# A change to a kernel

A Trainium2 kernel in raw Bass. Each change is traced through the code before it is run; then its result is given, and at the end why.

## The inputs

From the reference program:

~~~python
D_MODEL = 1024
BATCH = 1
SEQ = 2048
DEPTH = 1
D_MIX = D_MODEL
HG_HEADS = 4
HG_DK = 64
HG_DV = 64
HG_WIDTH = HG_HEADS * HG_DV
HG_CHUNK = 64
POOL_WINDOWS = (2, 4, 8, 16)
POOL_GROUPS = len(POOL_WINDOWS)
POOL_GDIM = 64
POOL_WIDTH = POOL_GROUPS * POOL_GDIM
ATT_HEADS = 8
ATT_KV_HEADS = 2
ATT_HDIM = 64
ATT_WIDTH = ATT_HEADS * ATT_HDIM
WINDOW = 128
ATT_BLOCK = WINDOW
D_FF = 2816
CONV_WIDTH = 3
EPS = 1e-6
IN_COLS = (HG_HEADS * HG_DK, HG_HEADS * HG_DK, HG_WIDTH, HG_WIDTH, POOL_WIDTH,
           ATT_WIDTH, ATT_KV_HEADS * ATT_HDIM, ATT_KV_HEADS * ATT_HDIM)
IN_SPLITS = tuple(int(s) for s in np.cumsum(IN_COLS)[:-1])
D_IN = sum(IN_COLS)
kernel_name = 'hymba_style_hybrid_block'
_drawn_inputs = setup_inputs
def setup_inputs(seed: int = 0) -> dict:
    key = jax.random.key(seed)
    ks = jax.random.split(key, 20)
    def nrm(k, shape, scale):
        return jax.random.normal(k, shape, jnp.float32) * scale
    return {
        'x': nrm(ks[0], (BATCH, SEQ, D_MODEL), 1.0),
        'c': nrm(ks[1], (BATCH, D_MODEL), 1.0),
        'w_ada': nrm(ks[2], (DEPTH, D_MODEL, 6 * D_MODEL), D_MODEL ** -0.5),
        'b_ada': nrm(ks[3], (DEPTH, 6 * D_MODEL), 0.01),
        'g_pre_mix': 1.0 + nrm(ks[4], (DEPTH, D_MODEL), 0.1),
        'g_post_mix': 1.0 + nrm(ks[5], (DEPTH, D_MODEL), 0.1),
        'w_in': nrm(ks[6], (DEPTH, D_MODEL, D_IN), D_MODEL ** -0.5),
        'hg_lb_logits': nrm(ks[7], (DEPTH, HG_HEADS * HG_DK), 1.0),
        'hg_norm': 1.0 + nrm(ks[8], (DEPTH, HG_DV), 0.1),
        'pool_w': nrm(ks[9], (DEPTH, POOL_GROUPS, POOL_GDIM, POOL_GDIM), POOL_GDIM ** -0.5),
        'pool_scale': 1.0 + nrm(ks[10], (DEPTH, POOL_WIDTH), 0.1),
        'attn_sinks': nrm(ks[11], (DEPTH, ATT_HEADS), 1.0),
        'w_out': nrm(ks[12], (DEPTH, D_MIX, D_MODEL), D_MIX ** -0.5),
        'g_pre_ffn': 1.0 + nrm(ks[13], (DEPTH, D_MODEL), 0.1),
        'g_post_ffn': 1.0 + nrm(ks[14], (DEPTH, D_MODEL), 0.1),
        'w_up': nrm(ks[15], (DEPTH, D_MODEL, 2 * D_FF), D_MODEL ** -0.5),
        'conv_w': nrm(ks[16], (DEPTH, CONV_WIDTH, 2 * D_FF), CONV_WIDTH ** -0.5),
        'conv_b': nrm(ks[17], (DEPTH, 2 * D_FF), 0.01),
        'w_down': nrm(ks[18], (DEPTH, D_FF, D_MODEL), D_FF ** -0.5),
    }
def setup_inputs(seed=0):
    import zlib
    import numpy as np
    out = dict(_drawn_inputs(seed))
    spreads = {}
    factors = {'b_ada': 3.644, 'attn_sinks': 8.0, 'conv_b': 8.0}
    for name, (base, spread) in spreads.items():
        noise = np.random.default_rng([zlib.crc32(name.encode()), seed]).standard_normal(out[name].shape)
        drawn = base * np.exp(spread * noise) if base else spread * noise
        out[name] = jnp.asarray(drawn.astype(out[name].dtype))
    for name, factor in factors.items():
        out[name] = (out[name] * factor).astype(out[name].dtype)
    return out
~~~

## The kernel

This version passes the check below. Parts that the changes do not touch are left out, as marked.

~~~python
import concourse.bass as bass
from concourse import mybir
from contextlib import ExitStack
P = 128
D = 1024
S = 2048
BT = 512
NB = S // BT
TT = BT // P
KD = D // P
DIN = 2048
FF = 2816
# ... lines 13 to 25 left out
U_IN, U_OUT = 16, 8
OFF_OUT = U_IN
OUT_K = ((4, 5), (6, 7), (0, 1), (2, 3))
NS = (2, 2, 2, 2, 3)
NF = len(NS)
LG = NF - 1
ST0 = tuple(sum(NS[:f]) for f in range(NF))
STEPS = sum(NS)
# ... lines 34 to 43 left out
DN_K = ((0, 1), (2,), (3, 4), (5,))
class Plan:
    def __init__(self, per_group):
        self.up, self.down, n = {}, {}, U_IN + U_OUT
        for f in range(NF):
            for i in range(NS[f]):
                for u in range(4):
                    self.up[f, i, u], n = n, n + 1
# ... lines 52 to 54 left out
        self.down[LG] = n
        self.units = n + 8
        self.up_of = {n: key for key, n in self.up.items()}
        self.dn_of = {self.down[f] + q: (f, q) for f in range(LG) for q in range(per_group)}
    def width(self, n):
        return 512 * len(DN_K[(n - self.down[LG]) % 4]) if n >= self.down[LG] else 1024
FIRST, REST = Plan(4), Plan(7)
assert FIRST.units % RING == 0
def row_of(n):
    if n < U_IN + U_OUT:
        return n
    if n in FIRST.up_of:
        return REST.up[FIRST.up_of[n]]
# ... lines 68 to 70 left out
    return REST.down[LG] + n - FIRST.down[LG]
def kept(n):
    return sum(row_of(m) is not None for m in range(n % RING, n + 1, RING))
def pair_of(n):
    if n in FIRST.up_of:
        f, i, u = FIRST.up_of[n]
        return (U_IN + U_OUT) // 2 + 2 * (ST0[f] + i) + u // 2, u % 2
    if n >= FIRST.down[LG]:
        v = n - FIRST.down[LG]
        return (U_IN + U_OUT) // 2 + 2 * STEPS + v // 2, v % 2
# ... lines 81 to 92 left out
def before(b):
    if not b:
        return 0, 0, 0
    return FIRST.units + (b - 1) * REST.units, Y_ADDS0 + (b - 1) * Y_ADDS, 6 * LG + (b - 1) * 7 * LG
Y_SUMS0 = (LG - 1) * 8
Y_ADDS0 = Y_SUMS0 + 8
Y_SUMS = 2 * len(ADDS) + (LG - 1) * 14
# ... lines 100 to 103 left out
        return ("y_copied", 4 * q + t + 1) if f == 0 else ("y_added", (f - 1) * 8 + 4 * q + t + 1)
    if f == 0:
        return ("y_copied", b * 8 + (2 * COPIES.index(q) + t + 1)) if q in COPIES else ("y_added", y0 + 2 * ADDS.index(q) + t + 1)
    return "y_added", y0 + (2 * len(ADDS) + (f - 1) * 14 + 2 * q + t + 1)
def final(b, t, n):
    return evac(b, LG - 1, FINAL[t // 2 * 2, n], t % 2) if b else evac(b, LG - 1, n, t)
E_IN = U_IN
EVACS = E_IN + 4 * STEPS
G_BANKS = (4, 7, 4, 7)
ADA_SETS = 6 * D // 512
ADA_PRE = 4
ADA_AFTER = {1: 4, 3: 5, 5: 6, 6: 7, 7: 8, 8: 9, 9: 10, 10: 11}
ADA_SLOT = ((0, 1), (2, 3), (4, 5), (6, 7), (0, 1), (2, 3), (8, 0), (1, 3), (8, 0), (1, 3), (7, 9), (0, 1))
ADA_BANK = 3
ADA_FIRST = (0, 2, 1, 3)
FILL_BANK = 7
FILL = {0: (13, 4, 8), 1: (14, 0, 2), 2: (14, 2, 5), 3: (14, 5, 8), 4: (15, 0, 2), 5: (15, 2, 4), 6: (15, 4, 6), 7: (15, 6, 8)}
def ada_use(e, h):
# ... lines 122 to 128 stand in the diff
    def __call__(self, ins):
        self.n += 1
        ins.then_inc(self.sem, 1)
        self.eng.wait_ge(self.sem, self.base + self.n)
def hymba_block(nc, x, c, w_ada, b_ada, g_pre_mix, g_post_mix, w_in, hg_norm, pool_w, pool_scale,
                attn_sinks, w_out, g_pre_ffn, g_post_ffn, w_up, conv_w, conv_b, w_down, out):
    fp32, f32r, bf16 = mybir.dt.float32, mybir.dt.float32r, mybir.dt.bfloat16
    i32 = mybir.dt.int32
    ALU = mybir.AluOpType
    ACT = mybir.ActivationFunctionType
    AX = mybir.AxisListType.X
    ds = bass.ds
    x_d = x.rearrange("b s d -> (b s) d")
    out_d = out.rearrange("b s d -> (b s) d")
    w_ada_d = w_ada.rearrange("l (k p) n -> p (l k) n", p=P)
    w_in_d = w_in.rearrange("l (k p) n -> p (l k) n", p=P)
    w_out_d = w_out.rearrange("l (k p) n -> p (l k) n", p=P)
    w_up_d = w_up.rearrange("l (k p) n -> p (l k) n", p=P)
# ... lines 147 to 149 left out
    with ctx:
        def sb(name, shape, dt=fp32, at=ctx):
            return at.enter_context(nc.sbuf_tensor(name, shape, dt))
        def sem(name):
            return ctx.enter_context(nc.semaphore(name))
# ... lines 155 to 239 left out
        wide.close()
        ZR = sb("ZR", [P, 2, 2 * TT, P // 2], fp32, early)
        early.close()
        late = ExitStack()
        SM = sb("SM", [P, 3, 4, WIN], fp32, late)
        PT = sb("PT", [P, 2, 2, 4, P], fp32, late)
        late.close()
        res = ExitStack()
        XR = sb("XR", [P, TT, D], fp32, res)
        res.close()
        mix.close()
        ffn = ExitStack()
        def fb(name, shape, dt=fp32):
            return sb(name, shape, dt, ffn)
        XN_ = fb("XN_place", [P, TT, D])
        pTh = fb("pTh", [P, 2, 7, 256], f32r)
        pTl = fb("pTl", [P, 2, 7, 256], f32r)
        Y = fb("Y", [P, TT, D])
# ... lines 258 to 264 stand in the diff
        sb("PV_place", [P, 2, 16 + BT], fp32, pre)
        AWQK = sb("AWQK", [P, 4, 512], fp32, pre)
        sb("B_A_place", [P, 2 * BT + TT * HH * P], fp32, pre)
        stage = sb("stage", [P, 3, P], fp32, pre)
        PW32 = sb("PW32", [P, 2, 64], fp32, pre)
        sb("VH_rest_place", [P, 512], fp32, pre)
        AWT = sb("AWT", [P, 4, 512], fp32, pre)
        pre.close()
        gk = ExitStack()
        AWG = sb("AWG", [P, 4, 512], fp32, gk)
        AWO = sb("AWO", [P, 4, 512], fp32, gk)
        gk.close()
        by512 = lambda y: y.rearrange("p (k n) -> p k n", n=512)
        AW = (by512(XT[:, 0:2, :].rearrange("p t d -> p (t d)")), by512(XT[:, 2:4, :].rearrange("p t d -> p (t d)")),
              AWA[:], AQ[:], by512(ZB[:].rearrange("p a n -> p (a n)")),
              AWZ[:], AWQK[:], AWT[:], AWG[:], AWO[:])
        DG = lambda i: AWZ[:, (i + 2) % 4, :]
        RB = lambda e: G[:, e % 4 // 2, (e % 2) * 512:(e % 2) * 512 + 512]
        ada_bank = lambda e: ADA_FIRST.index(e) if e < ADA_PRE else ADA_BANK
        ada_turn = lambda e: ADA_FIRST.index(e) if e < ADA_PRE else e
        unit_bank = lambda u, first: FILL_BANK if u >= 12 else u % ADA_BANK if first else u % RING
        ps = ctx.enter_context(nc.psum_tensor("ps", [P, 8, 512], fp32))
        names = """ada0 ada1 ada2 ada3 ada4 ada5 ada6 ada7 ada8 ada9 ada_taken ada_col ident_ready params2 mod_read ab_ready next_loaded next_sq next_r raw0 raw1 w_hi w_lo unit_done ada_mm params const_ready stage_tr stage_taken cact_ready dg_ready
          g_mm g_taken x_loaded out_stored prep_r xn_ready prep_tr t32_ready t32_hi xn_high y_read t32_split acc_taken softplus logk k_ready qk_ready
          b_ready q_softplus q_sub q_exp q_ready bexp qe_ready kdd kdexp kd_ready lev_sub lev_exp z_ready level_mm level_taken
          tok_tr tok_taken dstate_mm state_ready pool_ready pool_mm intra_mm hgo_mm hgo_taken oss_ready or_ready g_softplus g_sub g_exp o_squared o_ready hgt_tr
          k_copied att_hi att_lo p_norm p_norm_a recip vd_ready p_masked s_mm row_max probs es_ready p_tr p_copied pv_mm tile_done half_ready premul fin_r fin_done edges_ready tap_done conv_done gelu_done
# ... lines 292 to 297 stand in the diff
            width = FIRST.width(n)
            hi, lo = (flat3(w(n % RING))[:, 0:width] for w in (wh, wl))
            if n in FIRST.dn_of:
                return XN[:, FIRST.dn_of[n][1], :], hi, lo
            pair, half = pair_of(n)
            if n in FIRST.up_of or n < OFF_OUT:
                return raw[:, pair % 2, :, half * P:half * P + P], wh(n % RING), wl(n % RING)
            return flat3(raw[:, pair % 2, :, :])[:, half * 1024:half * 1024 + width], hi, lo
        def sum_place(n):
            f, q = REST.dn_of[n]
            return XN[:, SUM_AT[q], :], flat3(wh(slot_of(1, n))), flat3(wl(slot_of(1, n)))
        block = ctx.enter_context(nc.Block())
        @block.sync
        def _(sp):
            def rows(dst, p0, src, n):
                sp.dma_start(stage[p0:p0 + n, dst, :], src.rearrange("l (r q) -> (l r) q", q=P)).then_inc(s["params"], 16)
            def load(slot, src, kt):
                sp.dma_start(raw[:, slot, 0:kt, :], src).then_inc(s[f"raw{slot}"], 16)
# ... lines 316 to 374 left out
            def load_quarter(f, r):
                par, half = r % 2, r // 2
                j0 = 2 * ST0[f]
# ... lines 378 to 387 left out
            def store_out(b, last=False):
                for t in range(TT - 1 if last else TT):
                    sp.wait_ge(s["fin_done"], b * 8 + TT + t + 1)
                    sp.dma_start(out_d[ds(b * BT + t * P, P), :], XT[:, t, :]).then_inc(s["out_stored"], 16)
                for h in range(2 if last else 0):
# ... lines 393 to 395 left out
            def first_block():
# ... lines 397 to 447 left out
                def load_last(p):
                    rows_ = 2 * ST0[LG] + 3 * (p % 2)
                    pair, _ = pair_of(FIRST.down[LG] + 2 * p)
                    sp.dma_start(by512(flat3(raw[:, pair % 2, :, :])[:, 0:1536]),
                                 w_down_d[:, rows_:rows_ + 3, (p // 2) * 512:(p // 2) * 512 + 512]).then_inc(s[f"raw{pair % 2}"], 16)
                for n in range(OFF_OUT + U_OUT, FIRST.units):
                    sp.wait_ge(s["w_lo"], n + 1)
                    keep(n)
                    if n in FIRST.up_of:
                        f, i, u = FIRST.up_of[n]
                        k = 2 * (ST0[f] + i) + u // 2 + 2
                        if u % 2:
                            load_up(k) if k < 2 * STEPS else load_last(k - 2 * STEPS)
                        if 0 < f < LG and i == 0 and u == 3:
                            for r in range(4):
                                load_quarter(f, r)
                        if f == LG and i == 0 and u == 2:
                            load_next(0)
                    elif n >= FIRST.down[LG]:
                        p = (n - FIRST.down[LG]) // 2
                        if (n - FIRST.down[LG]) % 2 and p + 2 < 4:
# ... lines 469 to 477 left out
            def later_block(b, last):
# ... lines 479 to 487 left out
                for n in range(OFF_OUT + SLOTS, REST.units):
# ... lines 489 to 491 left out
                    if n in REST.up_of and b == 1:
                        f, i, u = REST.up_of[n]
                        if f < LG and i == 0 and u == 2:
# ... lines 495 to 500 left out
                    if n == REST.up[LG, 0, 2] and not last:
                        if b == 1:
                            sp.wait_ge(s["w_lo"], FIRST.units + 4 * LG)
                        load_next(b)
                for u in range(0 if last else SLOTS):
                    sp.wait_ge(s["unit_done"], ub_ + (REST.units + u - SLOTS + 1))
                    fetch(b + 1, u)
                store_out(b, last)
# ... lines 509 to 514 left out
        def _(pool):
# ... lines 516 to 568 left out
            def differ(f, turn, out_, a, c):
                for r in (a, c):
                    pool.wait_ge(s[f"dq{r}"], 16 * (LG + f + 1))
# ... lines 572 to 574 left out
            for f in range(LG):
# ... lines 576 to 584 left out
        def _(pe):
# ... lines 586 to 624 left out
            def one_block(b, first, last=False):
                plan = FIRST if first else REST
                ub_, eb_, tb = before(b)[0], b * EVACS, b * 20 + 8
                def weights(n):
                    if first:
                        pe.wait_ge(s["w_hi"], n + 1)
                        pe.wait_ge(s["w_lo"], n + 1)
                    elif b == 1 and is_sum(n):
                        f, q = REST.dn_of[n]
                        pe.wait_ge(s["w_hi"], FIRST.units + 4 * f + SUMS.index(q) + 1)
                        pe.wait_ge(s["w_lo"], FIRST.units + 4 * f + SUMS.index(q) + 1)
                    else:
                        pe.wait_ge(s[f"pair{slot_of(b, n)}"], 16 * fetched(b, n))
                def k_tile(slot, k, bank):
                    w = wh(slot)[:, k, :]
                    mm(ps[:, bank, :], w, hTh[:, k, :], start=(k == 0), stop=False)
                    mm(ps[:, bank, :], w, hTl[:, k, :], start=False, stop=False)
                    ins = mm(ps[:, bank, :], wl(slot)[:, k, :], hTh[:, k, :], start=False, stop=(k == KD - 1))
                    if k == KD - 1:
                        ins.then_inc(s["unit_done"], 1)
                def mixed(k, t):
# ... lines 646 to 656 stand in the diff
                            mm(ps[:, 4 * n + t, :], h, flat(wh, j), start=f, stop=False)
                            mm(ps[:, 4 * n + t, :], l, flat(wh, j), start=False, stop=False)
                            ins = mm(ps[:, 4 * n + t, :], h, flat(wl, j), start=False, stop=e)
                        if last and t < TT - 1:
                            ins.then_inc(s["tile_done"], 1)
                    ins.then_inc(s["unit_done"], 1)
                def k_tiles(u, k0, k1, halfway=None):
                    if k0 == 0:
                        weights(u)
                        if u > 12:
                            pe.wait_ge(s["acc_taken"], eb_ + u)
                        elif u == 12:
                            pe.wait_ge(s["level_taken"], b * 13 + 11)
                        elif first and u >= ADA_BANK:
                            pe.wait_ge(s["acc_taken"], u - ADA_BANK + 1)
                        elif not first and u >= RING:
                            pe.wait_ge(s["acc_taken"], eb_ + (u - RING + 1))
                    for k in range(k0, k1):
# ... lines 675 to 775 left out
                def tokens_v():
                    pe.wait_ge(s["acc_taken"], eb_ + 6)
                    token_major((0, 1), [two_tiles(UT, 0, g) for g in range(2)])
                def tokens_va():
                    pe.wait_ge(s["acc_taken"], eb_ + 8)
# ... lines 781 to 784 left out
                def tokens_g():
                    pe.wait_ge(s["acc_taken"], eb_ + 10)
# ... lines 787 to 809 left out
                pe.wait_ge(s["acc_taken"], eb_ + 12)
# ... lines 811 to 881 left out
                for x_ in range(8):
                    if x_ == 2:
                        pe.wait_ge(s["acc_taken"], eb_ + 14)
# ... lines 885 to 891 left out
                def out_unit(u):
# ... lines 893 to 896 left out
                    elif u < 4:
                        pe.wait_ge(s["t32_split"], tb + 2 * (i - 1))
                    product_tm(OFF_OUT + u, u // 4, OUT_K[i], 0, mixed, i == 0, i == 3,
                               None)
                def last_out_units():
                    flat = lambda w, v, j: w(slot_of(b, OFF_OUT + v)).rearrange("p k n -> p (k n)")[:, j * 512:j * 512 + 512]
                    for t in range(TT):
                        for v in (6, 7):
                            if t == 0:
                                weights(OFF_OUT + v)
                            for j, k in enumerate(OUT_K[v % 4]):
                                h, l = mixed(k, t)
                                mm(ps[:, 4 + t, :], h, flat(wh, v, j), start=False, stop=False)
                                mm(ps[:, 4 + t, :], l, flat(wh, v, j), start=False, stop=False)
                                ins = mm(ps[:, 4 + t, :], h, flat(wl, v, j), start=False, stop=(v == 7 and j == 1))
                            if t == TT - 1:
                                ins.then_inc(s["unit_done"], 1)
                            elif v == 7:
# ... lines 915 to 924 left out
                pe.wait_ge(s["acc_taken"], eb_ + E_IN)
# ... lines 926 to 941 left out
                last_out_units()
                def last_tile(k):
                    mm(ps[:, k, 3 * P:4 * P], XT[:, TT - 1, k * P:k * P + P], XN[:, TT - 1, 0:P],
                       start=True, stop=True).then_inc(s["prep_tr"], 1)
                for t in range(TT):
                    pe.wait_ge(s["xn_ready"], b * 8 + 4 + t + 1)
                    for k in range(4):
                        if t == TT - 1:
                            last_tile(k)
                        else:
                            transposed(k, k, (t,))
                    if t == 1:
                        pe.wait_ge(s["y_read"], b + 1)
                        for k in range(4, KD):
                            transposed(k, k, range(2))
                    if t == 2:
                        for k in range(4, KD):
                            transposed(k, k, (t,))
# ... lines 960 to 972 stand in the diff
                        for k in range(KD):
                            k_tile(slot_of(b, n), k, u)
                def first_two_up_units():
                    n = plan.up[0, 0, 0]
                    for k in range(KD + 1):
# ... lines 978 to 984 stand in the diff
                        if k:
                            k_tile(slot_of(b, n + 1), k - 1, 1)
                def up_tile(n, k):
                    slot = slot_of(b, n)
                    mm(ps[:, 0, :], wh(slot)[:, k, :], hTh[:, k, :], start=(k == 0), stop=False)
                    mm(ps[:, 0, :], wl(slot)[:, k, :], hTh[:, k, :], start=False, stop=False)
                    pe.wait_ge(s["t32_split"], tb + (4 + k + 1))
                    ins = mm(ps[:, 0, :], wh(slot)[:, k, :], hTl[:, k, :], start=False, stop=(k == KD - 1))
                    if k == KD - 1:
                        ins.then_inc(s["unit_done"], 1)
                def plain_half(f, half):
                    units = [FIRST.down[f] + 2 * half + par for par in range(2)]
                    for i in range(2):
                        for par, n in enumerate(units):
                            if i == 0:
                                weights(n)
                            pe.wait_ge(s["p_ready"], 2 * (ST0[f] + i) + par + 1)
                            w_hi_, w_lo_ = (flat3(w(n % RING))[:, i * 512:i * 512 + 512] for w in (wh, wl))
                            for t in range(TT):
                                if i == 0 and par == 0:
                                    if half:
                                        name, count = evac(0, f, 0, t)
                                    elif f:
                                        name, count = evac(0, f - 1, 1, t)
                                    else:
                                        name, count = "t32_ready", tb + 12
                                    pe.wait_ge(s[name], count)
                                h, l = hidden(2 * i + par, t)
                                mm(ps[:, 4 + t, :], h, w_hi_, start=(i == 0 and par == 0), stop=False)
                                mm(ps[:, 4 + t, :], l, w_hi_, start=False, stop=False)
                                ins = mm(ps[:, 4 + t, :], h, w_lo_, start=False, stop=(i == 1 and par == 1))
                                if i == 1 and par == 1 and t < TT - 1:
                                    ins.then_inc(s["dn_tile"], 1)
                            if i == 1:
                                ins.then_inc(s["unit_done"], 1)
                def down_unit(f, q):
                    n = REST.down[f] + q
                    weights(n)
                    for t in range(2):
# ... lines 1024 to 1030 stand in the diff
                        tok = slice(t * P, t * P + P)
                        bank = BANK[q] + t
                        for k in range(2):
                            pe.wait_ge(s["p_ready"], b * (2 * STEPS) + (2 * (ST0[f] + k) + (1 if LEFT[q] < 3 else 2)))
                            h, l = pTh[:, k, LEFT[q], tok], pTl[:, k, LEFT[q], tok]
                            w_hi_, w_lo_ = (flat3(w(slot_of(b, n)))[:, k * 512:k * 512 + 512] for w in (wh, wl))
                            mm(ps[:, bank, :], h, w_hi_, start=(k == 0 and q < 3), stop=False, skip_group_check=True)
                            mm(ps[:, bank, :], l, w_hi_, start=False, stop=False, skip_group_check=True)
                            ins = mm(ps[:, bank, :], h, w_lo_, start=False, stop=(k == 1), skip_group_check=True)
                        if t == 0:
                            ins.then_inc(s["dn_tile"], 1)
                    ins.then_inc(s["unit_done"], 1)
                def hidden(k, t):
# ... lines 1044 to 1049 stand in the diff
                            if u == 0:
                                pe.wait_ge(s["xn_ready"], b * 8 + 12)
                                pe.wait_ge(s["y_added"], before(b)[1] + (Y_SUMS0 if first else Y_SUMS))
                            for k in range(4) if u == 0 else (2 * (u - late) + 2, 2 * (u - late) + 3):
# ... lines 1054 to 1065 stand in the diff
                            else:
                                pe.wait_ge(s["t32_ready"], tb + 20)
# ... lines 1068 to 1074 stand in the diff
                        weights(n)
                    for t in range(TT):
                        for i, n in enumerate(units):
                            for j, k in enumerate(DN_K[2 + i]):
                                h, l = hidden(k, t)
                                w_hi_, w_lo_ = (flat3(w(slot_of(b, n)))[:, j * 512:j * 512 + 512] for w in (wh, wl))
                                mm(ps[:, 4 + t, :], h, w_hi_, start=False, stop=False)
                                mm(ps[:, 4 + t, :], l, w_hi_, start=False, stop=False)
                                ins = mm(ps[:, 4 + t, :], h, w_lo_, start=False, stop=(i == 1))
                            if t == TT - 1:
                                ins.then_inc(s["unit_done"], 1)
                            elif i == 1:
                                ins.then_inc(s["tile_done"], 1)
                first_two_up_units()
                up_units(0, 0, (2, 3))
                up_units(0, 1, range(4))
                for f in range(1, NF):
                    up_units(f, 0, (0, 1))
# ... lines 1093 to 1095 left out
                    for i in range(1, NS[f]):
# ... lines 1097 to 1103 left out
        def _(act):
            act.preload_act_table_set("natural_log_exp_and_others")
            def high(n):
                src, hi, _ = split_place(n)
                act.activation(hi, src, ACT.Copy).then_inc(s["w_hi"], 1)
# ... lines 1109 to 1118 left out
            def ada_take(e):
                act.wait_ge(s["ada_mm"], ada_turn(e) + 1)
                act.activation(RB(e), ps[:, ada_bank(e), :], ACT.Copy).then_inc(s["ada_taken"], 1)
# ... lines 1122 to 1149 left out
            def one_block(b, first, last=False):
                plan = FIRST if first else REST
                ub_, eb_, tb = before(b)[0], b * EVACS, b * 20 + 8
# ... lines 1153 to 1165 left out
                def sum_high(n):
# ... lines 1167 to 1174 left out
                    act.activation(hi, src, ACT.Copy).then_inc(s["w_hi"], 1)
                def modulation(u):
                    if first and u in ADA_AFTER:
# ... lines 1178 to 1180 left out
                        act.activation(MOD[:, 16 + 4 * i:20 + 4 * i], ps[:, ADA_BANK, 0:4], ACT.Copy).then_inc(s["mod_read"], 1)
# ... lines 1182 to 1193 left out
                def to32(q, src, scale=None, bias=None):
                    act.wait_ge(s["t32_split"], tb + (q - 1))
                    if scale is None:
                        ins = act.activation(T32[:, q % 2, :], src, ACT.Copy)
                    elif bias is None:
# ... lines 1199 to 1206 left out
                def take(e, dst):
                    act.activation(dst, ps[:, unit_bank(e, first), :], ACT.Copy).then_inc(s["acc_taken"], 1)
# ... lines 1209 to 1216 left out
                act.wait_ge(s["acc_taken"], eb_ + 2)
# ... lines 1218 to 1233 left out
                act.wait_ge(s["acc_taken"], eb_ + 4)
# ... lines 1235 to 1252 left out
                def token_tile(x_, dst):
                    act.wait_ge(s["tok_tr"], b * 7 + x_ + 1)
                    act.activation(dst, ps[:, 6 + x_ % 2, :], ACT.Copy).then_inc(s["tok_taken"], 1)
# ... lines 1256 to 1261 left out
                act.wait_ge(s["acc_taken"], eb_ + 7)
                level_exp(1)
                for kv in range(2):
                    for ph in range(2):
                        act.activation(KT[64 * ph:64 * ph + 64, kv, WIN:], F[64 * kv:64 * kv + 64, 0, :], ACT.Copy)\
# ... lines 1267 to 1294 left out
                def probs_copy(x_):
# ... lines 1296 to 1298 left out
                    act.activation(PT[:, x_ % 2, 1].rearrange("p n q -> p (n q)"), ps[:, 4, :], ACT.Copy)\
# ... lines 1300 to 1306 left out
                def att_high(x_):
                    t, hh = x_ % 4, x_ // 4
                    act.wait_ge(s["pv_mm"], b * 8 + x_ + 1)
                    act.activation(ATT[:, t, 0, 2 * hh:2 * hh + 2, :].rearrange("p j (c q) -> p j c q", c=2),
                                   ps[:, 5:7, 0:128].rearrange("p c (j q) -> p j c q", j=2), ACT.Copy)\
# ... lines 1312 to 1368 left out
                if first:
                    for i in range(4):
# ... lines 1371 to 1373 left out
                        act.activation(G[:, i // 2, (i % 2) * 512:(i % 2) * 512 + 512], ps[:, G_BANKS[i], :], ACT.Copy)\
# ... lines 1375 to 1405 left out
                    prep(1, k)
                for u in (2, 3):
                    refill(OFF_OUT + U_OUT + u)
                def up_step(f, i):
                    st_ = ST0[f] + i
                    m, jb = b * (4 * STEPS) + 4 * st_, b * (2 * STEPS) + 2 * st_
                    def take_up(u):
                        n = plan.up[f, i, u]
                        act.wait_ge(s["unit_done"], ub_ + (n + 1))
                        col = 2 * st_ + (u % 2) + NFF * (u // 2)
                        if jb + u % 2 > 1:
                            act.wait_ge(s["prod_ready"], jb - 1 + u % 2)
                        act.wait_ge(s["edges_ready"], b + 1)
                        for cols, bias in ((slice(2, BT), CW[:, 3, col:col + 1]), (slice(0, 1), EG[:, 0, col:col + 1]),
                                           (slice(1, 2), EG[:, 1, col:col + 1])):
                            ins = act.activation(cv[:, u, cols], ps[:, u, cols], ACT.Identity, scale=CW[:, 2, col:col + 1], bias=bias)
                        ins.then_inc(s["tap_done"], 1)
                        refill(n + RING)
# ... lines 1424 to 1430 stand in the diff
                        down(f - 1)
                    if f == LG and i == 1 and not last:
                        next_squares()
                    take_up(2)
                    gelu(0)
                    take_up(3)
                    gelu(1)
                    if f == LG and i == NS[LG] - 1:
                        act.preload_act_table_set("natural_log_exp_and_others")
                    flat = lambda y: y.rearrange("p a n -> p (a n)")
# ... lines 1441 to 1452 stand in the diff
                        copied = (range(TT) if q % 2 else ()) if first else range(2 if q in COPIES else 0)
                        for t in copied if f == 0 else ():
                            if t == len(copied) - 1:
                                act.wait_ge(s["unit_done"], ub_ + (n + 1))
                            else:
                                act.wait_ge(s["dn_tile"], before(b)[2] + (q // 2 * 3 + t + 1 if first else q + 1))
                            t0, half = (0, q // 2) if first else DEST[q]
                            act.activation(Y[:, t0 + t, half * 512:half * 512 + 512], ps[:, (4 if first else BANK[q]) + t, :],
                                           ACT.Copy).then_inc(s["y_copied"], 1)
                        refill(n + RING)
                        sum_high(n + SLOTS)
                def next_squares():
                    act.wait_ge(s["next_loaded"], b * 16 + 32)
                    act.wait_ge(s["t32_split"], tb + 12)
                    for t in range(TT):
                        act.wait_ge(s["next_sq"], (b + 1) * (TT + 1) + t)
                        next_square(t)
                    act.preload_act_table_set("natural_log_exp_and_others")
                    next_inv_rms((b + 1) * (TT + 1) + TT)
                    act.preload_act_table(ACT.Gelu_apprx_tanh)
                act.preload_act_table(ACT.Gelu_apprx_tanh)
                for f in range(NF):
                    for i in range(NS[f]):
                        up_step(f, i)
                for u in range(4):
                    if u:
                        refill(plan.down[LG] + u + RING)
                    for k in (range(4), (4, 5), (6, 7), ())[u] if not last else ():
                        prep(0, k)
                        if k == 1:
                            refill(plan.down[LG] + RING)
                sums_ = before(b)[1] + (Y_SUMS0 if first else Y_SUMS)
                if last:
                    for t in range(TT):
                        act.wait_ge(s["y_added"], sums_ + t + 1)
                        step(act.activation(cv[:, t, :], Y[:, t, 0:512], ACT.Square, accum_out=oh[:, 0, t:t + 1]))
                    step(act.activation(oh[:, 1, :], oh[:, 0, :], ACT.Identity, scale=1.0 / D, bias=eps[:]))
                    for t in range(TT):
                        act.wait_ge(s["y_added"], sums_ + 4 + t + 1)
                        step(act.activation(cv[:, t, :], Y[:, t, 512:], ACT.Square, accum_out=ss[:, 3, t:t + 1]))
# ... lines 1493 to 1504 left out
        def _(dve):
            V = nc.vector
            tt, ts, stt = V.tensor_tensor, V.tensor_scalar, V.scalar_tensor_tensor
            pre_ = Steps(dve, s["dve_up"])
# ... lines 1509 to 1577 left out
            def one_block(b, first, last=False):
                plan = FIRST if first else REST
                eb_, tb = b * EVACS, b * 20 + 8
# ... lines 1581 to 1598 left out
                flat = lambda y: y[:].rearrange("p a n -> p (a n)")
# ... lines 1600 to 1604 left out
                def level_sub(l):
# ... lines 1606 to 1608 left out
                    v = flat(B).rearrange("p (n w) -> p n w", w=2 * w)
                    tt(ZB[:, l % 2, :].rearrange("p (n w) -> p n w", w=2 * w), v,
                       v[:, :, w - 1:w].to_broadcast([P, BT // w, 2 * w]), ALU.subtract).then_inc(s["lev_sub"], 1)
                def level_mul(l):
                    w = LEVELS[l]
                    dve.wait_ge(s["lev_exp"], b * 12 + 2 * l + 2)
                    z, q, k = (y.rearrange("p (n w) -> p n w", w=2 * w) for y in (ZB[:, l % 2, :], flat(Q), flat(K)))
# ... lines 1616 to 1674 left out
                def window_pairs(a):
                    dve.wait_ge(s["acc_taken"], eb_ + 15 + a)
# ... lines 1677 to 1699 left out
                stt(flat(QE), flat(Q), 0.0, flat(QE), ALU.min, ALU.subtract).then_inc(s["q_sub"], 1)
                level_sub(1)
                dve.wait_ge(s["q_exp"], b + 1)
                stt(flat(Q), flat(Q), HD ** -0.5, flat(QE), ALU.mult, ALU.mult).then_inc(s["q_ready"], 1)
# ... lines 1704 to 1734 left out
                stt(flat(T2), flatGT, 0.0, flat(T2), ALU.min, ALU.subtract).then_inc(s["g_sub"], 1)
# ... lines 1736 to 1745 left out
                step(tt(flatGT, flatGT, flat(T2), ALU.mult))
# ... lines 1747 to 1751 left out
                T1o = flat(T1).rearrange("p (h n) -> p h n", n=HD)
# ... lines 1753 to 1787 left out
                def tile_done(ph, n, t):
                    if t < TT - 1:
                        dve.wait_ge(s["tile_done"], b * 12 + (6 * ph + 3 * n + t + 1))
                    else:
                        dve.wait_ge(s["unit_done"], before(b)[0] + ((plan.down[LG] if ph else OFF_OUT) + 4 * n + 4))
# ... lines 1793 to 1814 left out
                up = Steps(dve, s["dve_up"], (UP_STEPS0 + (b - 1) * UP_STEPS if b else 0) + n_pre)
                h0, h1 = halo[:, :, 0], halo[:, :, 1]
                up(tt(EG[:, 0, :], CW[:, 1, :], h1, ALU.mult))
                up(tt(EG[:, 2, :], CW[:, 0, :], h0, ALU.mult))
                up(tt(EG[:, 1, :], CW[:, 0, :], h1, ALU.mult))
                up(tt(EG[:, 0, :], EG[:, 0, :], EG[:, 2, :], ALU.add))
                up(tt(EG[:, 0, :], EG[:, 0, :], CW[:, 3, :], ALU.add))
                tt(EG[:, 1, :], EG[:, 1, :], CW[:, 3, :], ALU.add).then_inc(s["edges_ready"], 1)
                def finished(t, part):
                    dve.wait_ge(s["fin_r"], b * 2 * TT + TT + t + 1)
                    stt(XT[:, t, part], XN[:, t, part], rs[:, 3, t:t + 1], XT[:, t, part], ALU.mult, ALU.add)\
                        .then_inc(s["fin_done"], 1)
                def down(f):
# ... lines 1828 to 1839 left out
                    for q in range(7):
                        for t in range(0 if f == 0 and q in COPIES else 2):
# ... lines 1842 to 1845 left out
                            last_sum = max((g, p) for g in range(LG) for p in range(7) if DEST[p] == DEST[q] and (g, p) < (f, q))
# ... lines 1847 to 1851 left out
                def last_down():
                    sums_ = before(b)[1] + (Y_SUMS0 if first else Y_SUMS)
                    if not last:
                        for k in range(KD):
                            split(12 + k, k)
                    for n in range(2):
                        for t in range(TT):
                            tile_done(1, n, t)
                            name, count = final(b, t, n)
                            dve.wait_ge(s[name], count)
                            y = Y[:, t, n * 512:n * 512 + 512]
                            tt(y, y, ps[:, 4 * n + t, :], ALU.add).then_inc(s["y_added"], 1)
                            if last:
                                dve.wait_ge(s["y_added"], sums_ + (4 * n + t + 1))
                                step(tt(XN[:, t, n * 512:n * 512 + 512], y, G[:, 1, n * 512:n * 512 + 512], ALU.mult))
                                if n and t:
                                    finished(t - 1, slice(0, D))
                def up_step(f, i):
                    st_ = ST0[f] + i
                    m, jb = b * (4 * STEPS) + 4 * st_, b * (2 * STEPS) + 2 * st_
                    def conv(u):
                        col = 2 * st_ + (u % 2) + NFF * (u // 2)
                        tap = lambda n: CW[:, n, col:col + 1]
                        dve.wait_ge(s["tap_done"], m + (u + 1))
                        up(stt(cv[:, u, 1:], ps[:, u, 0:BT - 1], tap(1), cv[:, u, 1:], ALU.mult, ALU.add))
                        stt(cv[:, u, 2:], ps[:, u, 0:BT - 2], tap(0), cv[:, u, 2:], ALU.mult, ALU.add).then_inc(s["conv_done"], 1)
                        ts(halo[:, col, :], ps[:, u, BT - 2:], 1.0, None, ALU.mult).then_inc(s["acc_taken"], 1)
# ... lines 1879 to 1889 stand in the diff
                        tt(s4, a12, s2, ALU.subtract).then_inc(s["sums_ready"], 1)
                    def hidden_low(part):
                        dve.wait_ge(s["ph_ready"], jb + (part + 1))
# ... lines 1893 to 1905 stand in the diff
                    if f and i == 0:
                        down(f - 1)
                    if f == LG and i == 2 and not last:
                        dve.wait_ge(s["next_r"], b + 2)
                        for t in range(TT):
                            ts(XN[:, t, :], XN[:, t, :], rs[:, 0, t:t + 1], None, ALU.mult).then_inc(s["xn_ready"], 1)
                    conv(2)
                    gated(0)
                    conv(3)
                    gated(1)
                    if f < LG and not first:
                        token_half_sums()
                    hidden_low(0)
                    hidden_low(1)
                for f in range(NF):
                    for i in range(NS[f]):
                        up_step(f, i)
                assert up.n == (UP_STEPS if b else UP_STEPS0), up.n
                last_down()
                if last:
# ... lines 1926 to 1954 left out
~~~

## The check

Each version is built for the chip and then run in the instruction-level simulator with its race detector on. The run must end, and the outputs must be finite and agree with the reference within bounds. A version can fail by a data race, a semaphore race, a deadlock, NaN or inf, wrong values, a read of memory that it has not written, or a refusal by the build. The simulator fills memory that was never written with NaN and refuses most reads of bytes that still belong to an earlier tile.

## Change 1, to the kernel above

~~~diff
--- before.py
+++ after.py
@@ -122,7 +122,7 @@
     slot = ADA_SLOT[e][h]
     return slot, sum(s == slot for p in ADA_SLOT[:e] for s in p) + 1
 ACT_STEPS, DVE_STEPS = 28, 76
-UP_STEPS0, UP_STEPS = 4 * STEPS + 5, 7 * ST0[LG] + 4 * NS[LG] + 5
+UP_STEPS0, UP_STEPS = 4 * STEPS + 5, 8 * ST0[LG] + 4 * NS[LG] + 5
 class Steps:
     def __init__(self, eng, sem, base=0):
         self.eng, self.sem, self.base, self.n = eng, sem, base, 0
@@ -258,7 +258,7 @@
         EG = fb("EG", [P, 3, 2 * NFF])
         fb("EG_rest", [P, 4 * (2 + BT) - 6 * NFF])
         cv = fb("cv", [P, 4, BT])
-        P32 = fb("P32", [P, 8, 256])
+        P32 = fb("P32", [P, 5, 256])
         ffn.close()
         pre = ExitStack()
         XN__ = sb("XN_place2", [P, TT, D], fp32, pre)
@@ -292,6 +292,7 @@
           prod_ready sums_ready ph_ready p_ready y_added y_copied dn_tile t_added dq0 dq1 dq2 dq3 act_steps dve_steps dve_up act_ada pool_steps pe_fence dve_fence
           kept0 kept1 kept2 kept3 sum0 sum1 sum2 sum3 sum4 sum5 pair0 pair1 pair2 pair3 pair4 pair5""".split()
         s = {n: sem(n) for n in names}
+        products = lambda c0, c1: ps[:, 2:4, :].rearrange("p t n -> p (t n)")[:, c0:c1]
         hidden_at = lambda y, k: y[:].rearrange("p i j n -> p (i j n)")[:, k * BT:k * BT + BT]
         flat3 = lambda y: y.rearrange("p k n -> p (k n)")
         def split_place(n):
@@ -646,11 +647,11 @@
                     if k >= 4:
                         return ATT[:, t, 0, k - 4, :], ATT[:, t, 1, k - 4, :]
                     return hTh[:, k, t * P:t * P + P], hTl[:, k, t * P:t * P + P]
-                def product_tm(u, n, ks, ph, parts, first, last, bank_free=None):
+                def product_tm(u, n, ks, ph, parts, first, last, bank_waits=None):
                     flat = lambda w, j: w(slot_of(b, u)).rearrange("p k n -> p (k n)")[:, j * 512:j * 512 + 512]
                     for t in range(TT):
-                        if bank_free:
-                            pe.wait_ge(s[bank_free[0]], bank_free[1] + t)
+                        if bank_waits:
+                            pe.wait_ge(s[bank_waits[t][0]], bank_waits[t][1])
                         for j, k in enumerate(ks):
                             h, l = parts(k, t)
                             f, e = first and j == 0, last and j == len(ks) - 1
@@ -960,13 +961,20 @@
                 pe.wait_ge(s["xn_high"], b + 1)
                 for k in range(4, KD):
                     transposed(k, k, (TT - 1,)).then_inc(s["prep_tr"], 1)
+                def bank_free(at, u):
+                    if at < 4:
+                        pe.wait_ge(s["acc_taken"], eb_ + E_IN)
+                    elif u < 2:
+                        pe.wait_ge(s["prod_ready"], b * (2 * STEPS) + at // 4 * 2 - 1 + u)
+                    else:
+                        pe.wait_ge(s["p_ready"], b * (2 * STEPS) + at // 4 * 2)
                 def up_units(f, i, us):
                     for u in us:
                         n, at = plan.up[f, i, u], 4 * (ST0[f] + i) + u
                         weights(n)
                         if f == 0:
                             pe.wait_ge(s["t32_ready"], tb + (4 + u + 1))
-                        pe.wait_ge(s["acc_taken"], eb_ + (E_IN + at - 3))
+                        bank_free(at, u)
                         if f and i == 0 and u >= 2 and not first:
                             name, count = evac(b, f - 1, 4, u - 2)
                             pe.wait_ge(s[name], count)
@@ -978,7 +986,7 @@
                         if k < 2:
                             weights(n + k)
                             pe.wait_ge(s["t32_ready"], tb + (4 + k + 1))
-                            pe.wait_ge(s["acc_taken"], eb_ + (E_IN + k - 3))
+                            bank_free(0, k)
                         if k < KD:
                             pe.wait_ge(s["t32_hi"], b * 20 + (4 + k + 1))
                             up_tile(n, k)
@@ -1024,7 +1032,7 @@
                         if q < 2 and f == 0:
                             pe.wait_ge(s["t32_ready"], tb + 12)
                         elif q == 2:
-                            pe.wait_ge(s["acc_taken"], eb_ + (E_IN + 4 * (ST0[f] + 1) + 2 + t + 1))
+                            pe.wait_ge(s["p_ready"], b * (2 * STEPS) + 2 * (ST0[f] + 2))
                         else:
                             name, count = evac(b, *((f - 1, 6), (f - 1, 1), None, (f, 0), (f, 2), (f, 3), (f, 5))[q], t)
                             pe.wait_ge(s[name], count)
@@ -1044,6 +1052,8 @@
                     return tuple(y[:].rearrange("p i j n -> p (i j n)")[:, k * BT + t * P:k * BT + t * P + P] for y in (pTh, pTl))
                 def last_down():
                     late = 1 if first else 0
+                    made = b * (2 * STEPS) + 2 * STEPS
+                    first_half = [("prod_ready", made - 1), ("prod_ready", made), ("p_ready", made), ("p_ready", made)]
                     for u in range(8):
                         i, n = u % 4, plan.down[LG] + u
                         if not last and u in (0, 1 + late, 2 + late):
@@ -1054,12 +1064,9 @@
                                 if k >= 4:
                                     pe.wait_ge(s["t32_ready"], tb + (12 + k - 3))
                                 transposed(k, 4 + k % 4, range(TT)).then_inc(s["prep_tr"], 1)
-                        free = None
                         weights(n)
                         if u < 4:
                             pe.wait_ge(s["p_ready"], b * (2 * STEPS) + (2 * ST0[LG] + DN_K[i][-1] + 1))
-                            if u == 0:
-                                free = ("acc_taken", eb_ + EVACS - 3)
                         elif u == 4:
                             if last:
                                 pe.wait_ge(s["y_added"], before(b)[1] + (Y_SUMS0 if first else Y_SUMS))
@@ -1068,7 +1075,7 @@
                         elif u == 6 and last:
                             last_down_units()
                             break
-                        product_tm(n, u // 4, DN_K[i], 1, hidden, i == 0, i == 3, free)
+                        product_tm(n, u // 4, DN_K[i], 1, hidden, i == 0, i == 3, first_half if u == 0 else None)
                 def last_down_units():
                     units = [plan.down[LG] + u for u in (6, 7)]
                     for n in units:
@@ -1424,7 +1431,8 @@
                         sum_high(n + SLOTS)
                     def gelu(u):
                         act.wait_ge(s["conv_done"], m + (u + 1))
-                        act.activation(cv[:, u, :], cv[:, u, :], ACT.Gelu_apprx_tanh).then_inc(s["gelu_done"], 1)
+                        act.wait_ge(s["acc_taken"], eb_ + (E_IN + 4 * st_ + u + 1))
+                        act.activation(ps[:, u, :], cv[:, u, :], ACT.Gelu_apprx_tanh).then_inc(s["gelu_done"], 1)
                     take_up(0)
                     take_up(1)
                     if f and i == 0:
@@ -1441,12 +1449,12 @@
                     if f == LG or first:
                         for u in range(2):
                             act.wait_ge(s["prod_ready"], jb + (u + 1))
-                            act.activation(hidden_at(pTh, 2 * i + u), flat(P32[:, 2 * u:2 * u + 2, :]), ACT.Copy).then_inc(s["ph_ready"], 1)
+                            act.activation(hidden_at(pTh, 2 * i + u), ps[:, 2 + u, :], ACT.Copy).then_inc(s["ph_ready"], 1)
                         return
                     act.wait_ge(s["prod_ready"], jb + 2)
-                    act.activation(flat(pTh[:, i, 0:3, :]), flat(P32[:, 1:4, :]), ACT.Copy).then_inc(s["ph_ready"], 1)
+                    act.activation(flat(pTh[:, i, 0:3, :]), products(256, 1024), ACT.Copy).then_inc(s["ph_ready"], 1)
                     act.wait_ge(s["sums_ready"], (b - 1) * ST0[LG] + (st_ + 1))
-                    act.activation(flat(pTh[:, i, 3:7, :]), flat(P32[:, 4:8, :]), ACT.Copy).then_inc(s["ph_ready"], 1)
+                    act.activation(flat(pTh[:, i, 3:7, :]), flat(P32[:, 0:4, :]), ACT.Copy).then_inc(s["ph_ready"], 1)
                 def down(f):
                     for q in range(4 if first else 7):
                         n = plan.down[f] + q
@@ -1879,11 +1887,17 @@
                     def gated(u):
                         dve.wait_ge(s["gelu_done"], jb + (u + 1))
                         dve.wait_ge(s["conv_done"], m + (2 + u + 1))
-                        tt(P32[:, 2 * u:2 * u + 2, :].rearrange("p a n -> p (a n)"), cv[:, u, :], cv[:, 2 + u, :], ALU.mult)\
+                        dve.wait_ge(s["acc_taken"], eb_ + (E_IN + 4 * st_ + 2 + u + 1))
+                        cut = 256 if u == 0 and f < LG and not first else 0
+                        if cut:
+                            up(tt(P32[:, 4, :], ps[:, 0, 0:256], cv[:, 2, 0:256], ALU.mult))
+                        tt(ps[:, 2 + u, cut:], ps[:, u, cut:], cv[:, 2 + u, cut:], ALU.mult)\
                             .then_inc(s["prod_ready"], 1)
                     def token_half_sums():
-                        a21, a11, a22, a12, s1, s2, s3, s4 = (P32[:, j, :] for j in range(8))
+                        a11, a22, a12 = (products(256 * j, 256 * j + 256) for j in range(1, 4))
+                        s1, s2, s3, s4, a21 = (P32[:, j, :] for j in range(5))
                         dve.wait_ge(s["prod_ready"], jb + 2)
+                        dve.wait_ge(s["ph_ready"], jb + 1)
                         up(tt(s1, a21, a22, ALU.add))
                         up(tt(s3, a11, a21, ALU.subtract))
                         up(tt(s2, s1, a11, ALU.subtract))
@@ -1893,13 +1907,13 @@
                         flat_ = lambda y: y.rearrange("p a n -> p (a n)")
                         if f == LG or first:
                             k = 2 * i + part
-                            tt(hidden_at(pTl, k), flat_(P32[:, 2 * part:2 * part + 2, :]), hidden_at(pTh, k).bitcast(fp32),
+                            tt(hidden_at(pTl, k), ps[:, 2 + part, :], hidden_at(pTh, k).bitcast(fp32),
                                ALU.subtract).then_inc(s["p_ready"], 1)
                             return
                         if part:
                             dve.wait_ge(s["sums_ready"], (b - 1) * ST0[LG] + (st_ + 1))
                         of = slice(3, 7) if part else slice(0, 3)
-                        tt(flat_(pTl[:, i, of, :]), flat_(P32[:, of.start + 1:of.stop + 1, :]),
+                        tt(flat_(pTl[:, i, of, :]), (flat_(P32[:, 0:4, :]) if part else products(256, 1024)),
                            flat_(pTh[:, i, of, :].bitcast(fp32)), ALU.subtract).then_inc(s["p_ready"], 1)
                     conv(0)
                     conv(1)
~~~

### Trace

1. Hunks.
- `UP_STEPS` gains one step per group below `LG`.
- `P32` shrinks to `[P, 5, 256]`.
- `products` views banks 2:4 flat.
- `product_tm` takes per-tile waits.
- `bank_free` is new, on `acc_taken`, `prod_ready`, `p_ready`; it replaces two `acc_taken` waits.
- `down_unit` q=2 waits on `p_ready`.
- `last_down` uses `first_half` for banks 0 to 3.
- `gelu` writes bank u and waits on `acc_taken`.
- ACT high copies read banks 2, 3 or `P32[:, 0:4]`.
- `gated` writes bank 2+u, and a21 into `P32[:, 4]`.
- `token_half_sums` reads `products` and waits on `ph_ready`.
- `hidden_low` reads banks 2, 3 or `P32[:, 0:4]`.

2. Step count. `ST0 = (0,2,4,6,8)`, `STEPS` = 11. Per step: four `up` calls in `conv`, three in the sums, one for `cut` (u=0, f<LG, later blocks). That gives 8·8+12+5 = 81, the new constant. Block 0 has no cut: 49, unchanged. The assertion holds.

3. Legality. `gelu` and `gated` write fp32 into PSUM. Each `tt` takes at most one PSUM input: `ps[:, u]` with `cv`; `a21` (SBUF) with `a22`; `a11` with `a21`; `s1` with `a11`; `a12` with `s2`; `products` with `pTh`. The Trainium skill (PSUM — Partial Sum Buffer) allows VectorE one PSUM tensor input, which is why a21 sits in SBUF. `products(256, 1024)` runs contiguously from bank 2 into bank 3; "Advanced Engine Details and Errata" in the Trainium skill states that trn2 can read several banks in one instruction. All are legal.

4. Values. The old slots were a21 = product 0 columns 0:256, a11 = 256:512, a22 and a12 = halves of product 1. `products(256,512)` is bank 2's upper half, and 512:1024 is bank 3: the same data. s1 to s4 move to slots 0:4, and both readers follow. Columns 0:256 of bank 2 are unwritten under `cut` and not read. The layout matches.

5. Does `gelu(u)` overwrite bank u too early? The last DVE reader is the `halo` copy, which raises `acc_taken`. At b=0, step 0, the four halos give 17 to 20; `gelu(0)` waits for 16+0+0+1 = 17 and `gelu(1)` for 18. ACT's own `take_up` reads precede through `tap_done`. `gated(0)` waits for 19 and `gated(1)` for 20, the halos of banks 2 and 3. At the last step, `st_`=10, `gated(1)` waits for 16+40+4 = 60 = `EVACS`. The counts name the right instructions.

6. `bank_free`. For b=0, step 1: at=4 gives `prod_ready` 2−1+0 = 1, `gated(0)` of step 0, the last reader of bank 0; at=5 gives 2; at=6 and 7 give `p_ready` 2, both `hidden_low` calls of step 0. Those wait on `ph_ready`, so ACT's copies are done. The sums precede through `up`, and s4 through `sums_ready`. For b=1, at=43: `p_ready` 22+20 = 42, the end of step 9. For at<4 the wait on `eb_ + E_IN` is at least the old one; the previous block's use is closed by `first_half`: made = 22 gives `prod_ready` 21, 22 and `p_ready` 22, 22. The banks are free when PE writes.

7. Can the new waits form a cycle? PE runs `up_units(f, 0, (0, 1))`, then lines that are left out. These need step `st_−1` results, all issued on DVE and ACT before `down(f - 1)` in step `st_`. `down_unit(f, 2)` waits for `p_ready` 2(ST0+2), the end of group f, also earlier than `down(f)` on DVE. On ACT the order `take_up(2)`, `gelu(0)`, `take_up(3)`, `gelu(1)` feeds DVE's `conv(2)`, `gated(0)`, `conv(3)`, `gated(1)`. The sums wait for `ph_ready` jb+1, which needs only `prod_ready` jb+2, already raised. No cycle shows.

8. Down units on banks 0 to 3. `BANK` is left out. The old q=2 wait, `4 * (ST0[f] + 1) + 2 + t + 1`, was the halo of bank 2+t in the group's second step, so q=2 writes banks 2, 3; the new wait covers their last readers. `evac(b, f - 1, 4, u - 2)` stays. Could another q write banks 0, 1? `up_units(f, 0, (0, 1))` fills them before `down(f - 1)` on ACT and DVE, and only u ≥ 2 waits on an evacuation, so the printed lines leave them to the up units.

9. ACT against DVE in one bank. Block 0 and group `LG`: ACT copies bank 2 after `prod_ready` jb+1; DVE meanwhile runs `conv(3)` and `gated(1)` on banks 3 and 1. ACT copies bank 3 after jb+2; DVE's `hidden_low(0)` reads bank 2 after `ph_ready` jb+1, and `hidden_low(1)` bank 3 after jb+2. Later blocks: ACT reads banks 2 and 3 after `prod_ready` jb+2; the added `ph_ready` wait holds the sums until it ends; the second copy reads SBUF only. `gated(u)` writes bank 2+u after `take_up(2+u)` through `tap_done`. No two engines meet in a bank.

10. `P32` reuse. `gated(0)` writes slot 4 at step st; its earlier readers, s1 and s3 at st−1, are closed by `up`. s1 to s3 overwrite slots read by ACT's second copy at st−1, awaited in `hidden_low(1)`, and by that `tt` itself, which raises `p_ready`. PE awaited it before unit 2, and `unit_done`, `tap_done` carry it to `conv(2)`. Slot 4 is written before s1 reads it, with `up` between.

11. `cv` reuse. `cv[:, u]` for u<2 is now last read by `gelu(u)`, closed through `gelu_done` and `prod_ready`. `take_up(u)` waits for `prod_ready` jb−1+u%2: at jb=2, 1 or 2, `gated(u%2)` of the step before, the last reader of `cv[:, 2+u%2]`. Covered.

12. Accumulation bits. Up units begin with `start=(k == 0)` and `product_tm` with `start=f`; q=2 starts with `q < 3`. Engine writes seed no group in banks 0 to 3 on the printed lines, and q ≥ 3 follows evacuation waits that are unchanged.

13. Layout. `P32` shrinks by 3072 bytes per partition at the end of `ffn`. `EG`, `cv` and earlier tiles keep their addresses; nothing printed is allocated above it.

14. Changed chains. Block 0's `plain_half` uses banks 4 to 7 with unchanged waits. The `pTh` writes need the previous group's down matmuls ended; `prod_ready` jb+1 still follows unit 2, which follows those matmuls if the left-out lines keep that order. The new `bank_free` waits on `prod_ready` and `p_ready` are thresholds on counters raised in order by DVE, as were existing PE waits on `p_ready`.

15. Weighing. No fault is found on the printed lines; the residual risk lies in the left-out PE order and `BANK`. The riskiest new access is the sums reading banks 2 and 3 beside ACT's copy, closed by `dve.wait_ge(s["ph_ready"], jb + 1)`. The version is expected to pass.

Verdict before the run: it passes the check (chance of passing: 77 in 100).

### Result

The version passed the check. It also gave the right result on a Trainium2 chip.

## Why change 1 passed

A near version failed with a data race:

~~~text
PsumBankConflict: PSUM bank conflict (core 0): Activation READ(ps) and the earlier DVE READ(ps) both use PSUM bank 3, partitions 0-31, and nothing orders them: the earlier instruction is DVE instruction #767 and engine Activation is only synchronized with DVE instructions through #766.
Prior Instruction I-19887 : DVE TensorTensor wait:S[prod_ready]>=24 out=[dt.float32@P32_set:[[1280, 128], [1, 256]]] in=[dt.float32@P32_set+1024:[[1280, 128], [1, 256]], dt.float32@ps_set+1536:[[4096, 128], [1, 256]]] op=AluOpType.add  update:S[dve_up]++1
[cut]
~~~

From that version to this one:

~~~diff
--- before.py
+++ after.py
@@ -1898,4 +1898,5 @@
                         s1, s2, s3, s4, a21 = (P32[:, j, :] for j in range(5))
                         dve.wait_ge(s["prod_ready"], jb + 2)
+                        dve.wait_ge(s["ph_ready"], jb + 1)
                         up(tt(s1, a21, a22, ALU.add))
                         up(tt(s3, a11, a21, ALU.subtract))
~~~

The change moves the gated products into PSUM banks 2 and 3, so in later blocks two engines read them after `prod_ready` jb+2: ACT's copy of `products(256, 1024)` into `pTh` and DVE's `token_half_sums`. The Trainium skill (PSUM — Partial Sum Buffer) states that two engines on one bank × quadrant at once raise `PSUM_COLLISION`, reads against reads included; the message applies the same rule. The closing line is `dve.wait_ge(s["ph_ready"], jb + 1)`, which holds the sums until that copy has ended.

The near version lacks it. Its message names I-19887, a DVE add with `wait:S[prod_ready]>=24`, output `P32_set`, inputs `P32_set+1024` (slot 4, a21) and `ps_set+1536` (3·512, bank 3, a22): this is `tt(s1, a21, a22, ALU.add)`. The count fits b=1, step 0: jb = 22, jb+2 = 24. The Activation read is likely the copy of `products(256, 1024)`, released by the same count; its id is cut. ACT is synchronized only through DVE #766, likely `gated(1)`, not #767.

In the original kernel both engines read the products from `P32` in SBUF, where two reads need no order. With the wait at `ph_ready` 23 the copy precedes all four sums. The near version on a chip: not run.

The trace in hindsight. Step 9 decided it: it paired ACT's copy of banks 2 and 3 with the sums and named the `ph_ready` wait, the one line the near version lacks. One count in step 1 is false: `UP_STEPS` gains one per up step below `LG`, eight in all, not one per group; step 2 counts it rightly. Recounted: `UP_STEPS` 8·8+12+5 = 81, `UP_STEPS0` 49, `EVACS` 60, made = 22, 3072 bytes.

Several steps rested on left-out lines. Step 2 did not: its four `up` calls per step are printed, since `conv` holds one and is called four times. Steps 7 and 14 rested on the unseen PE order. Steps 8 and 12 inferred `BANK` from old waits. The pass settles these doubts: no cycle, no bank conflict, no bad accumulation; the chip run confirms the values.

To carry over. To carry over: when a change moves an intermediate from SBUF into a PSUM bank, list every pair of engines that reads or writes it and check that the two are ordered wherever they share a bank and quadrant, since reads by two engines released by the same count, with nothing else ordering them, conflict there though they were harmless in SBUF.
